# A change to a kernel

A Trainium2 kernel in Tile. Each change is traced through the code before it is run; then its result is given, and at the end why.

## The reference

~~~python
import jax, jax.numpy as jnp
from jax import lax
import numpy as np
D_MODEL = 1024
BATCH = 1
SEQ = 1024
DEPTH = 1
CHUNK = 64
LEFT_CHUNKS = 8
BAND = (LEFT_CHUNKS + 1) * CHUNK
ATT_HEADS = 8
ATT_HEAD_DIM = 64
ATT_WIDTH = ATT_HEADS * ATT_HEAD_DIM
MAX_REL = 128
LRU_WIDTH = D_MODEL
LRU_BLOCKS = 16
LRU_BLOCK = LRU_WIDTH // LRU_BLOCKS
CONV_WIDTH = 4
LRU_C = 8.0
D_FF = 2816
N_SUB = 3
EPS = 1e-6
PROJ_SIZES = (ATT_WIDTH, ATT_WIDTH, ATT_WIDTH, LRU_WIDTH, LRU_WIDTH, D_MODEL, D_MODEL)
PROJ_WIDTH = sum(PROJ_SIZES)
kernel_name = "hybrid_chunked_attn_rglru_macaron_block"
def rmsnorm(x, g):
    xf = x.astype(jnp.float32)
    y = xf * lax.rsqrt(jnp.mean(xf * xf, axis=-1, keepdims=True) + EPS)
    return (y * g.astype(jnp.float32)).astype(x.dtype)
def modulate(h, shift, scale):
    return h * (1 + scale[:, None, :]) + shift[:, None, :]
def swiglu(h, w_gu, w_down):
    g, u = jnp.split(h @ w_gu, 2, axis=-1)
    return (jax.nn.silu(g) * u) @ w_down
def chunked_attention(q, k, v, rel_bias):
    b, s, _ = q.shape
    nc = s // CHUNK
    q = q.reshape(b, nc, CHUNK, ATT_HEADS, ATT_HEAD_DIM)
    k = k.reshape(b, nc, CHUNK, ATT_HEADS, ATT_HEAD_DIM)
    v = v.reshape(b, nc, CHUNK, ATT_HEADS, ATT_HEAD_DIM)
    pad = ((0, 0), (LEFT_CHUNKS, 0), (0, 0), (0, 0), (0, 0))
    kp, vp = jnp.pad(k, pad), jnp.pad(v, pad)
    kb = jnp.concatenate([kp[:, j:j + nc] for j in range(LEFT_CHUNKS + 1)], axis=2)
    vb = jnp.concatenate([vp[:, j:j + nc] for j in range(LEFT_CHUNKS + 1)], axis=2)
    scores = jnp.einsum('bnqhd,bnkhd->bhnqk', q, kb).astype(jnp.float32) * (ATT_HEAD_DIM ** -0.5)
    qi = jnp.arange(CHUNK)[:, None]
    kj = jnp.arange(BAND)[None, :]
    rel = jnp.clip(qi - kj + LEFT_CHUNKS * CHUNK, -MAX_REL, MAX_REL) + MAX_REL
    bias = rel_bias.astype(jnp.float32)[:, rel]
    scores = scores + bias[None, :, None, :, :]
    valid = (jnp.arange(nc)[:, None] - LEFT_CHUNKS + jnp.arange(BAND)[None, :] // CHUNK) >= 0
    scores = jnp.where(valid[None, None, :, None, :], scores, jnp.finfo(jnp.float32).min)
    p = jax.nn.softmax(scores, axis=-1).astype(v.dtype)
    out = jnp.einsum('bhnqk,bnkhd->bnqhd', p, vb)
    return out.reshape(b, s, ATT_WIDTH)
def causal_depthwise_conv(x, w, bias):
    rhs = w[:, None, :]
    y = lax.conv_general_dilated(x, rhs, window_strides=(1,), padding=[(CONV_WIDTH - 1, 0)],
                                 dimension_numbers=('NWC', 'WIO', 'NWC'),
                                 feature_group_count=x.shape[-1])
    return y + bias
def block_diag_linear(x, w, bias):
    b, s, _ = x.shape
    xb = x.reshape(b, s, LRU_BLOCKS, LRU_BLOCK)
    return jnp.einsum('bsnk,nkj->bsnj', xb, w).reshape(b, s, LRU_WIDTH) + bias
def rg_lru(x, w_a, b_a, w_x, b_x, lam):
    r = jax.nn.sigmoid(block_diag_linear(x, w_a, b_a).astype(jnp.float32))
    i = jax.nn.sigmoid(block_diag_linear(x, w_x, b_x).astype(jnp.float32))
    log_a = -LRU_C * r * jax.nn.softplus(-lam.astype(jnp.float32))
    a = jnp.exp(log_a)
    mult = jnp.sqrt(-jnp.expm1(2.0 * log_a))
    u = mult * (i * x.astype(jnp.float32))
    def combine(left, right):
        a1, b1 = left
        a2, b2 = right
        return a1 * a2, a2 * b1 + b2
    _, h = lax.associative_scan(combine, (a, u), axis=1)
    return h.astype(x.dtype)
def mixer(h, w_in, rel_bias, conv_w, conv_b, lru_wa, lru_ba, lru_wx, lru_bx, lru_lambda,
          w_att_o, w_rec_o, w_out):
    proj = h @ w_in
    idx = [int(v) for v in np.cumsum(PROJ_SIZES)[:-1]]
    q, k, v, xr, yr, g_att, g_rec = jnp.split(proj, idx, axis=-1)
    att = chunked_attention(q, k, v, rel_bias) @ w_att_o
    xr = causal_depthwise_conv(xr, conv_w, conv_b)
    rec = (rg_lru(xr, lru_wa, lru_ba, lru_wx, lru_bx, lru_lambda) * jax.nn.gelu(yr)) @ w_rec_o
    merged = jax.nn.sigmoid(g_att) * att + jax.nn.sigmoid(g_rec) * rec
    return merged @ w_out
def sandwich(x, fn, g_pre, g_post, shift, scale, gate, res_w):
    h = modulate(rmsnorm(x, g_pre), shift, scale)
    y = rmsnorm(fn(h), g_post)
    return x + res_w * gate[:, None, :] * y
def setup_inputs(seed: int = 0) -> dict:
    key = jax.random.key(seed)
    ks = jax.random.split(key, 24)
    L, D, F, W = DEPTH, D_MODEL, D_FF, LRU_WIDTH
    nrm = lambda k, shape, fan_in: jax.random.normal(k, shape, jnp.float32) * (fan_in ** -0.5)
    u = jax.random.uniform(ks[20], (L, W), jnp.float32, 0.9, 0.999)
    p = u ** (1.0 / LRU_C)
    lam = jnp.log(p) - jnp.log1p(-p)
    return {
        "x": jax.random.normal(ks[0], (BATCH, SEQ, D), jnp.float32),
        "c": jax.random.normal(ks[1], (BATCH, D), jnp.float32),
        "w_ada": nrm(ks[2], (L, D, N_SUB * 3 * D), D) * 0.5,
        "b_ada": 0.02 * jax.random.normal(ks[3], (L, N_SUB * 3 * D), jnp.float32),
        "norm_pre": 1.0 + 0.05 * jax.random.normal(ks[4], (L, N_SUB, D), jnp.float32),
        "norm_post": 1.0 + 0.05 * jax.random.normal(ks[5], (L, N_SUB, D), jnp.float32),
        "ffn1_w_gu": nrm(ks[6], (L, D, 2 * F), D),
        "ffn1_w_down": nrm(ks[7], (L, F, D), F),
        "w_in": nrm(ks[8], (L, D, PROJ_WIDTH), D),
        "rel_bias": 0.5 * jax.random.normal(ks[9], (L, ATT_HEADS, 2 * MAX_REL + 1), jnp.float32),
        "conv_w": nrm(ks[10], (L, CONV_WIDTH, W), CONV_WIDTH),
        "conv_b": 0.02 * jax.random.normal(ks[11], (L, W), jnp.float32),
        "lru_wa": nrm(ks[12], (L, LRU_BLOCKS, LRU_BLOCK, LRU_BLOCK), LRU_BLOCK),
        "lru_ba": 0.02 * jax.random.normal(ks[13], (L, W), jnp.float32),
        "lru_wx": nrm(ks[14], (L, LRU_BLOCKS, LRU_BLOCK, LRU_BLOCK), LRU_BLOCK),
        "lru_bx": 0.02 * jax.random.normal(ks[15], (L, W), jnp.float32),
        "lru_lambda": lam,
        "w_att_o": nrm(ks[16], (L, ATT_WIDTH, D), ATT_WIDTH),
        "w_rec_o": nrm(ks[17], (L, W, D), W),
        "w_out": nrm(ks[18], (L, D, D), D),
        "ffn2_w_gu": nrm(ks[19], (L, D, 2 * F), D),
        "ffn2_w_down": nrm(ks[21], (L, F, D), F),
    }
def reference(x, c, w_ada, b_ada, norm_pre, norm_post, ffn1_w_gu, ffn1_w_down, w_in, rel_bias,
              conv_w, conv_b, lru_wa, lru_ba, lru_wx, lru_bx, lru_lambda, w_att_o, w_rec_o,
              w_out, ffn2_w_gu, ffn2_w_down):
    b = x.shape[0]
    c_act = jax.nn.silu(c)
    for l in range(DEPTH):
        mod = (c_act @ w_ada[l] + b_ada[l]).reshape(b, N_SUB, 3, D_MODEL)
        ffn1 = lambda h: swiglu(h, ffn1_w_gu[l], ffn1_w_down[l])
        mix = lambda h: mixer(h, w_in[l], rel_bias[l], conv_w[l], conv_b[l], lru_wa[l], lru_ba[l],
                              lru_wx[l], lru_bx[l], lru_lambda[l], w_att_o[l], w_rec_o[l], w_out[l])
        ffn2 = lambda h: swiglu(h, ffn2_w_gu[l], ffn2_w_down[l])
        x = sandwich(x, ffn1, norm_pre[l, 0], norm_post[l, 0], mod[:, 0, 0], mod[:, 0, 1], mod[:, 0, 2], 0.5)
        x = sandwich(x, mix, norm_pre[l, 1], norm_post[l, 1], mod[:, 1, 0], mod[:, 1, 1], mod[:, 1, 2], 1.0)
        x = sandwich(x, ffn2, norm_pre[l, 2], norm_post[l, 2], mod[:, 2, 0], mod[:, 2, 1], mod[:, 2, 2], 0.5)
    return x
_drawn_inputs = setup_inputs
def setup_inputs(seed=0):
    import zlib
    import numpy as np
    out = dict(_drawn_inputs(seed))
    spreads = {}
    factors = {'norm_post': 3.156, 'rel_bias': 3.193, 'conv_b': 3.043, 'lru_ba': 26.935, 'lru_bx': 8.0}
    for name, (base, spread) in spreads.items():
        noise = np.random.default_rng([zlib.crc32(name.encode()), seed]).standard_normal(out[name].shape)
        drawn = base * np.exp(spread * noise) if base else spread * noise
        out[name] = __import__('jax').numpy.asarray(drawn.astype(out[name].dtype))
    for name, factor in factors.items():
        out[name] = (out[name] * factor).astype(out[name].dtype)
    return out
~~~

## The kernel

This version passes the check below. Parts that the changes do not touch are left out, as marked.

~~~python
from contextlib import ExitStack
from functools import partial
from types import SimpleNamespace
import concourse.bass as bass
import concourse.tile as tile
from concourse import mybir
from concourse.masks import make_identity
from concourse._compat import with_exitstack
F32 = mybir.dt.float32
F32R = mybir.dt.float32r
BF16 = mybir.dt.bfloat16
# ... lines 12 to 18 stand in the diff
PSUM = bass.MemoryType.PSUM
DRAM = bass.MemoryType.DRAM
P = 128
S = 1024
D = 1024
KB = D // P
SB = S // P
DFF = 2816
NF = DFF // P
HEADS = 8
HD = 64
# ... lines 30 to 35 stand in the diff
def kernel_body(
    ctx: ExitStack,
    tc: tile.TileContext,
    x, c, w_ada, b_ada, norm_pre, norm_post, ffn1_w_gu, ffn1_w_down, w_in, rel_rows,
    conv_w, conv_b, lru_wa, lru_ba, lru_wx, lru_bx, lru_lambda, w_att_o, w_rec_o,
    w_out, ffn2_w_gu, ffn2_w_down, out,
    upto: int = 3,
):
# ... lines 44 to 47 left out
    w_in = w_in[0]
    cpool = ctx.enter_context(tc.tile_pool(name="cpool", bufs=1))
    hpool = ctx.enter_context(tc.tile_pool(name="hpool", bufs=16))
    wpool = ctx.enter_context(tc.tile_pool(name="wpool", bufs=4))
    pool = ctx.enter_context(tc.tile_pool(name="pool", bufs=1))
    dpool = ctx.enter_context(tc.tile_pool(name="dpool", bufs=1, space=DRAM))
    cnt = [0]
    tmp = [None]
    def nm(s):
        cnt[0] += 1
        return f"{s}_{cnt[0]}"
    def t4(name, dtype=F32, shape=(P, 1024)):
        return pool.tile(list(shape), dtype, tag="t4", bufs=22, name=nm(name))
    def tu(name, dtype=F32, shape=(P, 1024)):
        return tmp[0].tile(list(shape), dtype, tag="u", bufs=3, name=nm(name))
    def tv(name, shape=(P, 512)):
        return tmp[0].tile(list(shape), F32, tag="v", bufs=2, name=nm(name))
# ... lines 65 to 74 left out
    def bank(name):
        return ps[0].tile([P, 512], F32, tag="ps", bufs=nbank[0], name=nm(name))
# ... lines 77 to 92 left out
    def load_columns_b():
        rowsB = tu("rowsB", shape=(P, P))
        nc.scalar.dma_start(rowsB[0:32, :], conv_w.rearrange("o j (k p) -> (o j k) p", p=P))
        for i, v in enumerate((conv_b, lru_ba, lru_bx, lru_lambda)):
            nc.scalar.dma_start(rowsB[32 + 8 * i : 40 + 8 * i, :], v.rearrange("o (k p) -> (o k) p", p=P))
        pb = trbank("pb")
        nc.tensor.transpose(pb[:, 0:64], rowsB[0:64, :], ident[0:64, 0:64])
        nc.vector.tensor_copy(colsB, pb[:, 0:64])
# ... lines 101 to 128 stand in the diff
    scol = [cpool.tile([P, KB], F32, name=f"scol{i}") for i in range(3)]
    gtile = [None, None, None]
    def ada_acc(v, alloc):
        acc = alloc("acc")
        for k in range(KB):
            raw = wpool.tile([P, 1024], F32, tag="raw", bufs=3, name=nm("rawa"))
            nc.sync.dma_start(raw, w_ada[k * P : (k + 1) * P, v * D : (v + 1) * D])
            if k == 0:
                nc.vector.tensor_scalar(acc, raw, c_act[:, 0:1], None, op0=ALU.mult)
# ... lines 138 to 153 left out
        sub, kind = divmod(v, 3)
# ... lines 155 to 186 left out
        for kind in range(2):
# ... lines 188 to 197 left out
    def ada_gate(sub, res_w, alloc=tu):
# ... lines 199 to 203 left out
        g = tmp[0].tile([P, D], F32, tag="gate", bufs=1, name=nm("gate"))
        gtile[sub] = g
# ... lines 206 to 218 left out
        for _ in range(n):
# ... lines 220 to 231 left out
        nc.scalar.activation(junk, src, AF.Square, scale=D ** -0.5, accum_out=r)
# ... lines 233 to 235 left out
    def new_h():
        hh = [hpool.tile([P, S], F32R, tag="h", bufs=16, name=nm("hh")) for _ in range(KB)]
        hl = [hpool.tile([P, S], F32R, tag="h", bufs=16, name=nm("hl")) for _ in range(KB)]
        return hh, hl
    def lo_h(sh, k, h32, hh, hl):
        sl = slice(sh * 512, (sh + 1) * 512)
        nc.vector.tensor_tensor(hl[k][:, sl], h32, hh[k][:, sl].bitcast(F32), op=ALU.subtract)
    def evac_h(sub, sh, k, pt, hh, hl, on_act, with_lo=True):
        sl = slice(sh * 512, (sh + 1) * 512)
# ... lines 245 to 254 left out
    def make_h(sub, sh, xhs, hh, hl, ks=range(KB), on_act=(1, 0)):
        for k in ks:
            pt = trbank("pt")
            for i in range(4):
                nc.tensor.transpose(pt[:, i * P : (i + 1) * P], xhs[i][:, k * P : (k + 1) * P], ident)
            evac_h(sub, sh, k, pt, hh, hl, on_act[k % 2])
    class Epilogue:
        def __init__(self, sub, xin, xout, eps, make):
            self.sub, self.xin, self.xout, self.eps, self.make = sub, xin, xout, eps, make
            self.y, self.r, self.r2, self.xr = {}, {}, {}, {}
            self.ready = []
        def fetch(self, sb):
            if sb < SB and sb not in self.xr:
# ... lines 268 to 281 stand in the diff
            xr, y = self.xr[sb], self.y[sb]
            nc.vector.scalar_tensor_tensor(xr, y, self.r.pop(sb), xr, op0=ALU.mult, op1=ALU.add)
            nc.sync.dma_start(self.xout[sb * P : (sb + 1) * P, :], xr)
            if self.make:
                self.r2[sb] = rstd_of(xr, EPS)
# ... lines 287 to 305 stand in the diff
            g = gtile[self.sub]
            sq = [small("sq"), small("sq")]
            halves = [slice(0, 512), slice(512, 1024)]
            for h, sl in enumerate(halves):
                junk = tmp[0].tile([P, D], BF16, tag="junk", bufs=2, name=nm("junk"))
                nc.vector.tensor_tensor(y[:, sl], y[:, sl], pd[h], op=ALU.add)
                nc.scalar.activation(junk[:, sl], y[:, sl], AF.Square, scale=D ** -0.5, accum_out=sq[h])
# ... lines 313 to 322 left out
    def mm3(dst, w, kk, xhk, xlk, sh, first, last):
        sl = slice(sh * 512, (sh + 1) * 512)
        wh, wl = w
        nc.tensor.matmul(dst, wh[:, kk, :], xhk[:, sl], start=first, stop=False)
        nc.tensor.matmul(dst, wh[:, kk, :], xlk[:, sl], start=False, stop=False)
        nc.tensor.matmul(dst, wl[:, kk, :], xhk[:, sl], start=False, stop=last)
    def proj(w, xh, xl, shs=(0, 1), n=KB):
        dst = [bank("pj") for _ in shs]
        for k in range(n):
            for d, sh in zip(dst, shs):
                mm3(d, w, k, xh[k], xl[k], sh, k == 0, k == n - 1)
        return dst
    def ffn(sub, w_gu, w_down, hh, hl, xin, xout, on_half):
        chunks, fb = [], 0
# ... lines 337 to 355 left out
        wts, raws = {}, {}
        def weights(fb, which=None):
# ... lines 358 to 363 left out
        def load(fb, i):
            if (fb, i) in wts or (fb, i) in raws:
                return
            spare = fb == 2 and sub == 0
            shape = [P, KB, P]
            if spare:
                raw = t4("sr", F32, shape)
            elif fb == 1 and sub == 0:
                raw = tu("sr", F32, shape)
            else:
                raw = wpool.tile(shape, F32, tag="raw", bufs=3, name=nm("raw"))
            c0 = i * DFF + fb * P
            nc.sync.dma_start(raw, w_gu[:, c0 : c0 + P].rearrange("(k p) n -> p k n", p=P))
            raws[fb, i] = raw, spare
        def cut(fb, i):
            if (fb, i) not in raws:
                return
            raw, spare = raws.pop((fb, i))
            shape = [P, KB, P]
            if spare:
                hi, lo = t4("sh", F32R, shape), t4("sl", F32R, shape)
            else:
                hi = wpool.tile(shape, F32R, tag="wh", bufs=4, name=nm("wh"))
                lo = wpool.tile(shape, F32R, tag="wl", bufs=4, name=nm("wl"))
            split(raw, hi, lo, nc.gpsimd if fb < 3 and sub == 0 else nc.vector)
            wts[fb, i] = hi, lo
        acc = {}
        def part(fb, sh, k):
            for i in range(2):
# ... lines 393 to 398 stand in the diff
            rounded(*gated(fb, sh, tv))
        def gu_start(nstart):
            for fb in range(nstart):
                weights(fb)
            for sh in range(2):
                for fb in range(nstart):
                    wg, wu = wts[fb, 0], wts[fb, 1]
                    (pg,) = proj(wg, hh, hl, (sh,))
                    (pu,) = proj(wu, hh, hl, (sh,))
                    act_part(fb, sh, pg, pu)
            weights(nstart)
        def gu(fb):
# ... lines 411 to 413 left out
            wg, wu = wts[fb, 0], wts[fb, 1]
            pg = proj(wg, hh, hl)
            weights(fb + 1)
            pu = proj(wu, hh, hl)
            for sh in range(2):
# ... lines 419 to 424 stand in the diff
                raw = wpool.tile([P, 1024], F32, tag="raw", bufs=3, name=nm("rawd"))
                nc.sync.dma_start(raw, w_down[fb * P : (fb + 1) * P, :])
                hi = t4("dh", F32R)
                lo = t4("dl", F32R)
                nc.scalar.copy(hi, raw)
                nc.gpsimd.tensor_tensor(lo, raw, hi.bitcast(F32), op=ALU.subtract)
                res.append((hi, lo))
            return res
        def down(ci, dw):
# ... lines 434 to 440 stand in the diff
            last = ci == len(chunks) - 1
            epi = Epilogue(sub, xin, xout, EPS, on_half)
            for sb in range(SB):
                tk = slice(sb * P, (sb + 1) * P)
                pd = [bank("pd"), bank("pd")]
                tail = last and sb == SB - 1 and on_half is None
                n = len(fbs)
                for hs in ((0,), (1,)) if tail else ((0, 1),):
                    for i, fb in enumerate(fbs):
                        ah, al = acts[fb]
                        wh, wl = dw[i]
# ... lines 452 to 457 left out
                if tail:
                    epi.push_last(sb, yacc[sb], pd)
                    return
                if ci == 0:
                    yacc[sb] = t4("yacc")
                for h in range(2):
                    sl = slice(h * 512, (h + 1) * 512)
                    if ci == 0:
                        nc.scalar.copy(yacc[sb][:, sl], pd[h])
                    else:
# ... lines 468 to 478 stand in the diff
                gu(fb)
            for ci in range(len(chunks)):
                dw = down_w(chunks[ci])
                nxt = chunks[ci + 1] if ci + 1 < len(chunks) else []
                n = len(nxt) if ci + 2 == len(chunks) else 1
                for fb in nxt[:n]:
                    gu(fb)
                if not nxt:
                    bg_flush()
# ... lines 488 to 494 stand in the diff
        lam = colsB[:, 56:64]
        def col(n):
# ... lines 497 to 520 left out
        lru.update(cp=cp, cm=cm, ha=ha, hx=hx)
    def lru_phase(hh, hl, tail):
        rec_h, rec_l = [], []
        def gate_w(b):
            raw = wpool.tile([P, 2, P], F32, tag="raw", bufs=3, name=nm("rawg"))
# ... lines 526 to 529 left out
            hi = wpool.tile([P, 2, P], F32R, tag="wh", bufs=4, name=nm("gh"))
            lo = wpool.tile([P, 2, P], F32R, tag="wl", bufs=4, name=nm("gl"))
            split(raw, hi, lo)
            return hi, lo
        def xr_part(b, sh, pj, st):
            sl = slice(sh * 512, (sh + 1) * 512)
            if sh == 0:
                st["xr"], st["xc"] = tu("xr"), t4("xc")
            nc.scalar.copy(st["xr"][:, sl], pj)
            nc.scalar.activation(
                st["xc"][:, sl], pj, AF.Identity,
                bias=colsB[:, 32 + b : 33 + b], scale=colsB[:, 24 + b : 25 + b],
            )
        def conv(b, st):
            xr, xc = st["xr"], st["xc"]
            for d in (1, 2, 3):
                col = (3 - d) * 8 + b
                nc.vector.scalar_tensor_tensor(
                    xc[:, d:], xr[:, : S - d], colsB[:, col : col + 1], xc[:, d:], op0=ALU.mult, op1=ALU.add
                )
            st["xh"], st["xl"] = [], []
            for sh in range(2):
                sl = slice(sh * 512, (sh + 1) * 512)
                h = tmp[0].tile([P, 512], F32R, tag="v", bufs=2, name=nm("xch"))
                l = tmp[0].tile([P, 512], F32R, tag="junk", bufs=2, name=nm("xcl"))
                nc.scalar.copy(h, xc[:, sl])
                nc.vector.tensor_tensor(l, xc[:, sl], h.bitcast(F32), op=ALU.subtract)
                st["xh"].append(h)
                st["xl"].append(l)
# ... lines 559 to 565 stand in the diff
                g, y = st["g"], st["y"]
                nc.scalar.activation(g, y, AF.Square)
                nc.vector.tensor_scalar(g, g, 0.044715, 1.0, op0=ALU.mult, op1=ALU.add)
                nc.vector.tensor_tensor(g, g, y, op=ALU.mult)
                nc.scalar.activation(g, g, AF.Tanh, scale=0.7978845608028654)
                nc.vector.scalar_tensor_tensor(g, g, 1.0, y, op0=ALU.add, op1=ALU.mult)
        def gates(b, st, wts):
            wh, wl = wts
            tr, ti = t4("tr"), t4("ti")
            for sh in range(2):
                sl = slice(sh * 512, (sh + 1) * 512)
                for i, (dst, bias) in enumerate(((tr, lru["ha"]), (ti, lru["hx"]))):
                    pg = trbank("pgate") if i == 0 else bank("pgate")
                    mm3(pg, (wh, wl), i, st["xh"][sh], st["xl"][sh], 0, True, True)
                    nc.scalar.activation(dst[:, sl], pg, AF.Tanh, bias=bias[:, b : b + 1], scale=0.5)
            st["tr"], st["ti"] = tr, ti
        def scan(b, st):
# ... lines 583 to 590 left out
            nc.vector.scalar_tensor_tensor(ti, ti, 1.0, st["xc"], op0=ALU.add, op1=ALU.mult)
            nc.gpsimd.tensor_tensor(ti, ti, q, op=ALU.mult)
            nc.vector.tensor_tensor_scan(q, a, ti, 0.0, op0=ALU.mult, op1=ALU.add)
            nc.vector.tensor_tensor(a, q, st["g"], op=ALU.mult)
            rh, rl = t4("rh", F32R), t4("rl", F32R)
            nc.scalar.copy(rh, a)
            nc.vector.tensor_tensor(rl, a, rh.bitcast(F32), op=ALU.subtract)
            rec_h.append(rh)
# ... lines 599 to 630 stand in the diff
            if n < KB:
                specs["gr", n] = partial(prep_cols, w_in, C_GR + n * P)
            if n > 0:
                specs["ro", n - 1] = partial(prep_cols, w_rec_o[0], (n - 1) * P)
        for n in ("q", "k"):
            specs[n, 0] = partial(prep_cols, w_in, (C_Q if n == "q" else C_K))
        return specs
    def rec_out_phase(hh, hl, rec_h, rec_l, wts, part):
        def gate(n):
# ... lines 640 to 643 left out
        nxt = gate(0)
# ... lines 645 to 653 left out
    def att_phase(hh, hl, wts0, tg_dram, n_ga):
# ... lines 655 to 661 left out
        ):
            ps[0] = psM
            nbank[0] = 2
            tmp[0] = tmpB
            lo_, up = slice(0, HD), slice(HD, P)
            def v_w(half, i):
                c0 = C_V + half * 256
                return prep(
                    w_in[i * 512 : (i + 1) * 512, c0 : c0 + 256].rearrange("(k p) n -> p k n", p=P), [P, 4, 256]
                )
            specs = {("v", 0, 0): partial(v_w, 0, 0), ("v", 0, 1): partial(v_w, 0, 1)}
            def spec_qk(p):
                specs["q", p] = partial(prep_cols, w_in, C_Q + p * P)
                specs["k", p] = partial(prep_cols, w_in, C_K + p * P)
            def spec_ga(n):
                specs["ga", n] = partial(prep_cols, w_in, C_GA + n * P)
            plan = {0: [("qk", 1), ("ga", 0)], 1: [("qk", 2), ("v", 1)], 2: [("qk", 3), ("ga", 1)],
                    3: [("ga", n) for n in range(2, n_ga)]}
            for p in range(4):
                for kind, n in plan[p]:
                    if kind == "qk":
                        spec_qk(n)
                    elif kind == "ga":
                        spec_ga(n)
                    else:
                        specs["v", 1, 0] = partial(v_w, 1, 0)
                        specs["v", 1, 1] = partial(v_w, 1, 1)
            wts = Weights(specs, ahead=1)
            def pproj(w, sh):
                d = bank("pj")
                sl = slice(sh * 512, (sh + 1) * 512)
                wh, wl = w
# ... lines 694 to 701 left out
            def qk(p, out_t):
# ... lines 703 to 705 left out
                for sh in range(2):
                    sl = slice(sh * 512, (sh + 1) * 512)
                    pj = yield from pproj(src["q", p], sh)
# ... lines 709 to 713 left out
                    nc.vector.scalar_tensor_tensor(
                        q1[lo_, sl], pj[up], sc, q1[up, sl].bitcast(F32), op0=ALU.mult, op1=ALU.subtract
                    )
                    yield 1.0
                kt = [[t4("k0h", F32R), t4("k0l", F32R)], [t4("k1h", F32R), t4("k1l", F32R)]]
                for sh in range(2):
                    sl = slice(sh * 512, (sh + 1) * 512)
                    pj = yield from pproj(src["k", p], sh)
                    for h, own in enumerate((lo_, up)):
                        kh, kl = kt[h]
                        for rows in (lo_, up):
                            nc.scalar.copy(kh[rows, sl], pj[own])
                        nc.vector.tensor_tensor(kl[own, sl], pj[own], kh[own, sl].bitcast(F32), op=ALU.subtract)
                        nc.scalar.copy(kl[up if h == 0 else lo_, sl], kl[own, sl].bitcast(F32))
                    yield 1.0
                out_t[p] = ((q0, q1), kt)
            def vproj(half, out_t):
                vt = []
                for sp in range(4):
                    pv = bank("pv")
                    for j in range(2):
                        tk = slice((2 * sp + j) * P, (2 * sp + j + 1) * P)
                        dst = pv[:, j * 256 : (j + 1) * 256]
                        for k in range(KB):
                            wh, wl = wts["v", half, k // 4]
# ... lines 739 to 746 left out
                    src = pv.rearrange("p (a i d) -> p a i d", i=2, d=HD)
# ... lines 748 to 771 left out
            def window(qb):
                kb0 = max(0, qb - 4)
                return kb0, (qb - kb0 + 1)
# ... lines 775 to 853 left out
            def weight_of(p):
                return sum({"qk": 96.0, "v": 96.0, "ga": 48.0}[k] for k, _ in plan[p])
            with tc.manual_schedule(engines={PE_ENGINE}):
# ... lines 857 to 862 left out
                prev = None
                gen, credit, rate = None, 0.0, 0.0
                def fill(share):
                    nonlocal gen, credit
                    credit += share
                    while gen is not None and credit > 0:
                        try:
                            credit -= next(gen)
                        except StopIteration:
                            gen = None
                def drain():
                    nonlocal gen, credit
                    while gen is not None:
                        fill(1.0)
                    credit = 0.0
                for i, u in enumerate(units):
                    p, h, qb = u
                    if h == 0 and qb == 0:
                        drain()
                        gen = filler(p)
                        tot = sum(window(b)[1] + 2 for b in range(SB)) * 2 - (window(SB - 1)[1] + 2)
                        rate = weight_of(p) / tot
                    share = rate * (window(qb)[1] + 2)
                    if i + 1 < len(units):
                        n = units[i + 1]
                        if n[1] == 0 and n[2] == 0:
                            drain()
                        pe_after = scores(n)
                    fill(share * 0.5)
                    if prev is not None:
                        values(*prev)
                    prev = (u, probs_t(u, pe_next))
                    pe_next = pe_after
                    fill(share * 0.5)
                drain()
                values(*prev)
        for p in range(4):
            att_h.append(atts[p][0])
            att_l.append(atts[p][1])
        return att_h, att_l
    def merge_phase(hh, hl, att_h, att_l, tg_dram, n_ga, part):
        mh, ml = [None] * KB, [None] * KB
        order = list(range(n_ga, KB)) + list(range(n_ga))
        specs = {}
        for i, n in enumerate(order):
            if n >= n_ga:
                specs["ga", n] = partial(prep_cols, w_in, C_GA + n * P)
# ... lines 910 to 914 left out
        wts = Weights(specs)
        def gate(n):
# ... lines 917 to 923 left out
        nxt = gate(order[0])
        for i, n in enumerate(order):
# ... lines 926 to 928 left out
            if i + 1 < KB:
                nxt = gate(order[i + 1])
            pa = proj(wts["ao", n], att_h, att_l, n=4)
            for sh in range(2):
                sl = slice(sh * 512, (sh + 1) * 512)
                nc.vector.scalar_tensor_tensor(tg[:, sl], tg[:, sl], 1.0, pa[sh], op0=ALU.add, op1=ALU.mult)
            nc.vector.scalar_tensor_tensor(tg, pr, 0.25, tg, op0=ALU.mult, op1=ALU.add)
            h, l = t4("mh", F32R), t4("ml", F32R)
            nc.scalar.copy(h, tg)
            nc.vector.tensor_tensor(l, tg, h.bitcast(F32), op=ALU.subtract)
            mh[n], ml[n] = h, l
# ... lines 940 to 947 stand in the diff
                w_out[0, kp * 256 : (kp + 1) * 256, dh * 512 : (dh + 1) * 512].rearrange("(t p) n -> p t n", p=P),
                [P, 2, 512],
# ... lines 950 to 973 stand in the diff
        acc4 = tmp[0].tile([P, 2, 2, 2, P], F32, tag="gate", bufs=1, name=nm("acc4"))
        load_columns()
        def ld(*items):
            for it in items:
                if it[0] == "x":
                    xt[it[1]] = t4("x0")
# ... lines 980 to 987 left out
        def norm_x(sb, on_act=False):
# ... lines 989 to 998 left out
        def h_act(sh, k, on_act=True):
# ... lines 1000 to 1010 left out
        for sb in range(4):
# ... lines 1012 to 1104 left out
        for fb in (1, 2):
# ... lines 1106 to 1109 left out
    def skew_bias_rows():
        for h in range(HEADS):
            row = rel_rows[h : h + 1, :]
            src = bass.AP(tensor=row.tensor, offset=row.offset, ap=[[0, P], [1, 767]])
            nc.sync.dma_start(relrep[h : h + 1, :].rearrange("o (r t) -> (o r) t", t=767), src)
    x1 = dpool.tile([S, D], F32, name="x1")
    x2 = dpool.tile([S, D], F32, name="x2")
    with tc.tile_pool(name="psA", bufs=1, space=PSUM) as psA, tc.tile_pool(name="tmpA", bufs=1) as tmpA:
        ps[0], tmp[0] = psA, tmpA
        with tc.manual_schedule(engines=ALL_ENGINES):
            hh, hl = new_h()
# ... lines 1121 to 1135 stand in the diff
    n_ga = 5
    att_h, att_l = att_phase(hh, hl, wts, tg_dram, n_ga)
    with tc.tile_pool(name="psB", bufs=1, space=PSUM) as psB, tc.tile_pool(name="tmpC", bufs=1) as tmpC:
        ps[0], tmp[0] = psB, tmpC
# ... lines 1140 to 1154 stand in the diff
_OUTS = [((1, 1024, 1024), 'float32')]
def _layout(inputs):
    import numpy as _np
    d = {k: _np.ascontiguousarray(v) for k, v in inputs.items()}
    rb = d.pop("rel_bias")[0]
# ... lines 1160 to 1175 left out
    for i, (shape, dtype) in enumerate(_OUTS):
# ... lines 1177 to 1181 left out
    got = tuple(r.results[0][f"out_{i}_dram"] for i in range(len(_OUTS)))
    return got[0]
~~~

## The check

Each version is built for the chip and then run in the instruction-level simulator with its race detector on. The run must end, and the outputs must be finite and agree with the reference within bounds. A version can fail by a data race, a semaphore race, a deadlock, NaN or inf, wrong values, a read of memory that it has not written, or a refusal by the build. The simulator fills memory that was never written with NaN and refuses most reads of bytes that still belong to an earlier tile. Tile gives a tile its slot at its first write; tiles of one tag take their slots in the order in which the code first writes them, while other ready work may be reordered; a deadlock over slots is found when the kernel is built. The race detector takes semaphore waits and drains, with what follows from them, as order. Queue order serves between TensorE's matmuls and transposes, except in the row-tile case below; on another engine it does not order a compute instruction's write after an earlier compute instruction's read, whatever the distance. It also counts as data races, when nothing orders them, two engines on one PSUM bank and 32-partition quadrant, reads included; two matmuls from different row tiles of one tiling mode into one bank and quadrant; and two Pool instructions in which different Q7 cores both read or both write the same 16 partitions, the cores being counted from each operand's start partition. A wait on an engine's compute instruction covers its earlier compute instructions. Most reads of SBUF or PSUM bytes last written under another tensor's name are refused, padding included.

## Change 1, to the kernel above

~~~diff
--- before.py
+++ after.py
@@ -12,7 +12,7 @@
 AF = mybir.ActivationFunctionType
 ALU = mybir.AluOpType
 PE_ENGINE = mybir.EngineType.PE
-VECTOR_ENGINES = {mybir.EngineType.DVE, mybir.EngineType.Activation, mybir.EngineType.Pool}
+CORE_ENGINES = {PE_ENGINE, mybir.EngineType.DVE, mybir.EngineType.Activation, mybir.EngineType.Pool}
 ALL_ENGINES = {
     mybir.EngineType.PE, mybir.EngineType.DVE, mybir.EngineType.Activation, mybir.EngineType.Pool, mybir.EngineType.SP
 }
@@ -30,6 +30,10 @@
 AW = 512
 EPS = 1e-6
 NEG = -1e30
+HEAD_WAIT = 8
+YG_DVE = ()
+LATE = 6
+NORM_ACT = ()
 BG = 3
 CHUNKS = (3, 3, 3, 3, 3, 3, 1, 3)
 @with_exitstack
@@ -101,28 +105,29 @@
     def split(raw, hi, lo, eng=None):
         nc.scalar.copy(hi, raw)
         (eng or nc.vector).tensor_tensor(lo, raw, hi.bitcast(F32), op=ALU.subtract)
-    def prep(src, shape):
+    def prep(src, shape, eng=None):
         raw = wpool.tile(shape, F32, tag="raw", bufs=3, name=nm("raw"))
         nc.sync.dma_start(raw, src)
         hi = wpool.tile(shape, F32R, tag="wh", bufs=4, name=nm("wh"))
         lo = wpool.tile(shape, F32R, tag="wl", bufs=4, name=nm("wl"))
-        split(raw, hi, lo)
+        split(raw, hi, lo, eng)
         return hi, lo
-    def prep_cols(w, c0, rows=D):
+    def prep_cols(w, c0, rows=D, eng=None):
         return prep(
-            w[:, c0 : c0 + P].rearrange("(k p) n -> p k n", p=P), [P, rows // P, P]
+            w[:, c0 : c0 + P].rearrange("(k p) n -> p k n", p=P), [P, rows // P, P], eng
         )
     class Weights:
         def __init__(self, specs, ahead=2):
             self.specs, self.ahead, self.got = specs, ahead, {}
             self.order = list(specs)
             self.n = 0
-        def __getitem__(self, key):
-            upto_ = min(self.order.index(key) + self.ahead, len(self.order) - 1)
-            while self.n <= upto_:
+        def fetch(self, n):
+            while self.n < min(n, len(self.order)):
                 k = self.order[self.n]
                 self.got[k] = self.specs[k]()
                 self.n += 1
+        def __getitem__(self, key):
+            self.fetch(self.order.index(key) + 1 + self.ahead)
             return self.got[key]
     c_act = cpool.tile([P, KB], F32, name="c_act")
     acol = [cpool.tile([P, KB], F32, name=f"acol{i}") for i in range(3)]
@@ -268,14 +273,17 @@
                 self.xr[sb] = tu("xr")
                 nc.sync.dma_start(self.xr[sb], self.xin[sb * P : (sb + 1) * P, :])
         def push(self, sb, y):
+            if sb == SB - 1:
+                self.drain(2)
             self.fetch(sb)
             self.y[sb] = y
             self.r[sb] = rstd_of(y, self.eps)
-            self.update(sb - 1)
+            eng = nc.vector if sb in YG_DVE or sb == SB - 1 else nc.gpsimd
+            eng.tensor_tensor(y, y, gtile[self.sub], op=ALU.mult)
+            self.norm(sb - 3)
+            if sb < LATE:
+                self.update(sb - 1)
             self.fetch(sb + 1)
-            nc.gpsimd.tensor_tensor(y, y, gtile[self.sub], op=ALU.mult)
-            self.norm(sb - 2)
-            self.drain(3)
         def update(self, sb):
             if sb not in self.r:
                 return
@@ -287,19 +295,30 @@
         def norm(self, sb):
             if sb not in self.r2:
                 return
-            nc.vector.tensor_scalar(self.y[sb], self.xr[sb], self.r2.pop(sb), None, op0=ALU.mult)
+            if sb in NORM_ACT:
+                nc.scalar.activation(self.y[sb], self.xr[sb], AF.Copy, scale=self.r2.pop(sb))
+            else:
+                nc.vector.tensor_scalar(self.y[sb], self.xr[sb], self.r2.pop(sb), None, op0=ALU.mult)
             if sb % 4 == 3:
                 self.ready += [(sb // 4, k) for k in range(KB)]
         def drain(self, n):
             for _ in range(min(n, len(self.ready))):
                 half, k = self.ready.pop(0)
                 self.make(half, [self.y[half * 4 + i] for i in range(4)], (k,))
-        def finish(self):
-            for sb in range(SB - 3, SB):
-                self.update(sb)
-                self.norm(sb)
-                self.drain(3)
-            self.drain(2 * KB)
+        def finish(self, head):
+            for i, _ in enumerate(head):
+                if i >= HEAD_WAIT or (self.ready and self.ready[0][0] == 0):
+                    self.drain(1)
+                if i == 0:
+                    self.update(SB - 3)
+                    self.update(SB - 2)
+                    self.norm(SB - 3)
+                if i == 2:
+                    self.update(SB - 1)
+                    self.norm(SB - 2)
+                if i == 5:
+                    self.norm(SB - 1)
+            self.drain(KB)
         def push_last(self, sb, y, pd):
             self.fetch(sb)
             xr = self.xr[sb]
@@ -393,6 +412,25 @@
                 if k == 0:
                     acc[fb, sh, i] = bank("pj")
                 mm3(acc[fb, sh, i], wts[fb, i], k, hh[k], hl[k], sh, k == 0, k == KB - 1)
+        def fetch_raw():
+            for i in range(2):
+                load(0, i)
+            load(1, 0)
+        def fetch(n):
+            for fb in range(n):
+                for i in range(2):
+                    load(fb, i)
+                    cut(fb, i)
+        def head():
+            for fb in range(2):
+                for k in range(KB):
+                    part(fb, 0, k)
+                    yield
+                finish(fb, 0)
+            for fb in range(2):
+                for k in range(KB):
+                    part(fb, 1, k)
+                finish(fb, 1)
         def gated(fb, sh, alloc):
             return gate_mul(fb, sh, acc.pop((fb, sh, 0)), acc.pop((fb, sh, 1)), alloc)
         def finish(fb, sh):
@@ -419,6 +457,7 @@
                 act_part(fb, sh, pg[sh], pu[sh])
             bg(BG)
         yacc = [None] * SB
+        ahead = None
         def down_w(fbs):
             res = []
             for fb in fbs:
@@ -434,7 +473,7 @@
             if ci < len(chunks) - 1:
                 down_chunk(ci, dw)
                 return
-            with tc.manual_schedule(engines=VECTOR_ENGINES):
+            with tc.manual_schedule(engines=CORE_ENGINES):
                 down_chunk(ci, dw)
         def down_chunk(ci, dw):
             fbs = chunks[ci]
@@ -468,11 +507,13 @@
                         nc.vector.tensor_tensor(yacc[sb][:, sl], yacc[sb][:, sl], pd[h], op=ALU.add)
                 if last:
                     epi.push(sb, yacc[sb])
-            if last:
-                epi.finish()
-        def run(half_cb):
-            nonlocal on_half
-            on_half = half_cb
+                    if ahead and sb in (0, 3):
+                        ahead.fetch(1 + sb // 3)
+            if ahead and last:
+                epi.finish(ahead.head())
+        def run(half_cb, next_phase=None):
+            nonlocal on_half, ahead
+            on_half, ahead = half_cb, next_phase
             if not acts:
                 gu_start(2)
             for fb in chunks[0]:
@@ -488,7 +529,10 @@
                 down(ci, dw)
                 for fb in nxt[n:]:
                     gu(fb)
-        return SimpleNamespace(run=run, load=load, cut=cut, part=part, finish=finish, gated=gated, rounded=rounded)
+        return SimpleNamespace(
+            run=run, load=load, cut=cut, part=part, finish=finish, gated=gated, rounded=rounded,
+            fetch_raw=fetch_raw, fetch=fetch, head=head,
+        )
     C_Q, C_K, C_V, C_XR, C_YR, C_GA, C_GR = 0, 512, 1024, 1536, 2560, 3584, 4608
     lru = {}
     def lru_constants():
@@ -559,7 +603,7 @@
         def yr_part(b, sh, pj, st):
             sl = slice(sh * 512, (sh + 1) * 512)
             if sh == 0:
-                st["y"] = tmp[0].tile([P, S], F32, tag="gate", bufs=1, name=nm("y"))
+                st["y"] = t4("y") if b < 2 else tmp[0].tile([P, S], F32, tag="gate", bufs=1, name=nm("y"))
             nc.scalar.copy(st["y"][:, sl], pj)
             if sh == 1:
                 st["g"] = tu("g")
@@ -599,32 +643,47 @@
             rec_l.append(rl)
         st = [dict() for _ in range(KB)]
         specs = {}
+        for b in range(2):
+            eng = nc.gpsimd if b else None
+            specs["x", b] = partial(prep_cols, w_in, C_XR + b * P, eng=eng)
+            specs["y", b] = partial(prep_cols, w_in, C_YR + b * P, eng=eng)
         for b in range(KB):
-            specs["x", b] = partial(prep_cols, w_in, C_XR + b * P)
-            if b > 0:
-                specs["g", b - 1] = partial(gate_w, b - 1)
-            specs["y", b] = partial(prep_cols, w_in, C_YR + b * P)
-        specs["g", KB - 1] = partial(gate_w, KB - 1)
+            specs["g", b] = partial(gate_w, b)
+            if b + 2 < KB:
+                specs["x", b + 2] = partial(prep_cols, w_in, C_XR + (b + 2) * P)
+                specs["y", b + 2] = partial(prep_cols, w_in, C_YR + (b + 2) * P)
         specs.update(tail)
         wts = Weights(specs)
-        for sh in range(2):
-            (pj,) = proj(wts["x", 0], hh, hl, (sh,))
-            xr_part(0, sh, pj, st[0])
-            (pj,) = proj(wts["y", 0], hh, hl, (sh,))
-            yr_part(0, sh, pj, st[0])
-        conv(0, st[0])
-        for b in range(KB):
-            n = b + 1
-            if n < KB:
-                for sh, pj in enumerate(proj(wts["x", n], hh, hl)):
-                    xr_part(n, sh, pj, st[n])
-                conv(n, st[n])
-            gates(b, st[b], wts["g", b])
-            if n < KB:
-                for sh, pj in enumerate(proj(wts["y", n], hh, hl)):
-                    yr_part(n, sh, pj, st[n])
-            scan(b, st[b])
-        return rec_h, rec_l, wts
+        def head():
+            for b in range(2):
+                d = [bank("pj"), bank("pj")]
+                for k in range(KB):
+                    for i, kind in enumerate("xy"):
+                        mm3(d[i], wts.got[kind, b], k, hh[k], hl[k], 0, k == 0, k == KB - 1)
+                    yield
+                    if b == 0 and k in (3, 5):
+                        wts.fetch(3 + k // 4)
+                xr_part(b, 0, d[0], st[b])
+                yr_part(b, 0, d[1], st[b])
+        def rest():
+            for kind, part in (("x", xr_part), ("y", yr_part)):
+                (pj,) = proj(wts.got[kind, 0], hh, hl, (1,))
+                part(0, 1, pj, st[0])
+            conv(0, st[0])
+            for b in range(KB):
+                n = b + 1
+                shs = (1,) if n == 1 else (0, 1)
+                if n < KB:
+                    for sh, pj in zip(shs, proj(wts["x", n], hh, hl, shs)):
+                        xr_part(n, sh, pj, st[n])
+                    conv(n, st[n])
+                gates(b, st[b], wts["g", b])
+                if n < KB:
+                    for sh, pj in zip(shs, proj(wts["y", n], hh, hl, shs)):
+                        yr_part(n, sh, pj, st[n])
+                scan(b, st[b])
+            return rec_h, rec_l, wts
+        return SimpleNamespace(fetch=wts.fetch, head=head, rest=rest)
     def rec_specs():
         specs = {}
         for n in range(KB + 1):
@@ -940,8 +999,8 @@
             bg(3)
         bg_flush()
         return mh, ml
-    def out_phase(mh, ml, xin, xout, on_half):
-        epi = Epilogue(1, xin, xout, 4 * EPS, on_half)
+    def out_phase(mh, ml, xin, xout, make, ahead):
+        epi = Epilogue(1, xin, xout, 4 * EPS, make)
         wts = Weights({
             (sh, dh, kp): partial(
                 prep,
@@ -950,24 +1009,55 @@
             )
             for sh in range(2) for dh in range(2) for kp in range(4)
         })
-        for sh in range(2):
-            ys = [t4("y") for _ in range(4)]
-            for dh in range(2):
-                po = [bank("po") for _ in range(4)]
+        ys = {}
+        def mm(dst, sb, w, kp):
+            wh, wl = w
+            tk = slice(sb * P, (sb + 1) * P)
+            for t in range(2):
+                k = kp * 2 + t
+                nc.tensor.matmul(dst, mh[k][:, tk], wh[:, t, :], start=k == 0, stop=False)
+                nc.tensor.matmul(dst, mh[k][:, tk], wl[:, t, :], start=False, stop=False)
+                nc.tensor.matmul(dst, ml[k][:, tk], wh[:, t, :], start=False, stop=k == KB - 1)
+        def put(sb, dh, po):
+            if dh == 0:
+                ys[sb] = t4("y")
+            nc.scalar.copy(ys[sb][:, dh * 512 : (dh + 1) * 512], po)
+        def group(sh, dh, between):
+            po = [bank("po") for _ in range(4)]
+            for kp in range(4):
+                w = wts[sh, dh, kp]
+                for i in range(4):
+                    mm(po[i], sh * 4 + i, w, kp)
+                between(kp)
+            return po
+        for dh in range(2):
+            for i, po in enumerate(group(0, dh, lambda kp: None)):
+                put(i, dh, po)
+        with tc.manual_schedule(engines=CORE_ENGINES):
+            left = group(1, 0, lambda kp: epi.push(kp, ys[kp]))
+            w = [wts[1, 1, kp] for kp in range(4)]
+            put(4, 0, left[0])
+            put(5, 0, left[1])
+            epi.norm(1)
+            epi.update(3)
+            epi.norm(2)
+            epi.norm(3)
+            for sb in range(4, SB):
+                po = bank("po")
                 for kp in range(4):
-                    wh, wl = wts[sh, dh, kp]
-                    for t in range(2):
-                        k = kp * 2 + t
-                        for i in range(4):
-                            tk = slice((sh * 4 + i) * P, (sh * 4 + i + 1) * P)
-                            nc.tensor.matmul(po[i], mh[k][:, tk], wh[:, t, :], start=k == 0, stop=False)
-                            nc.tensor.matmul(po[i], mh[k][:, tk], wl[:, t, :], start=False, stop=False)
-                            nc.tensor.matmul(po[i], ml[k][:, tk], wh[:, t, :], start=False, stop=k == KB - 1)
-                for i in range(4):
-                    nc.scalar.copy(ys[i][:, dh * 512 : (dh + 1) * 512], po[i])
-            for i in range(4):
-                epi.push(sh * 4 + i, ys[i])
-        epi.finish()
+                    mm(po, sb, w[kp], kp)
+                    if sb > 4:
+                        epi.drain(1)
+                if sb == SB - 1:
+                    ahead.fetch(1)
+                if sb >= 6:
+                    put(sb, 0, left[sb - 4])
+                put(sb, 1, po)
+                epi.push(sb, ys[sb])
+                if sb == 6:
+                    ahead.fetch_raw()
+            ahead.fetch(2)
+            epi.finish(ahead.head())
     def startup(f1, hh, hl):
         xt = [None] * SB
         raws, wraw = {}, {}
@@ -1121,15 +1211,17 @@
             f1 = ffn(0, ffn1_w_gu, ffn1_w_down, hh, hl, x, out if upto == 1 else x1, None)
             startup(f1, hh, hl)
         load_columns_b()
+        lru_constants()
+        skew_bias_rows()
         bgq.extend([ada_gate(0, 0.5), ada_cols(3), ada_cols(4), ada_cols(6), ada_cols(7)])
-        nxt = new_h() if upto > 1 else None
-        f1.run((lambda sh, xhs, ks: make_h(1, sh, xhs, *nxt, ks)) if nxt else None)
         if upto == 1:
+            f1.run(None)
             return
+        nxt = new_h()
+        lru_run = lru_phase(*nxt, rec_specs())
+        f1.run(lambda sh, xhs, ks: make_h(1, sh, xhs, *nxt, ks), lru_run)
         hh, hl = nxt
-        skew_bias_rows()
-        lru_constants()
-        rec_h, rec_l, wts = lru_phase(hh, hl, rec_specs())
+        rec_h, rec_l, wts = lru_run.rest()
         part = dpool.tile([D, S], F32, name="part")
         tg_dram = dpool.tile([D, S], F32, name="tg_dram")
         rec_out_phase(hh, hl, rec_h, rec_l, wts, part)
@@ -1140,15 +1232,11 @@
         nbank[0] = 6
         bgq.append(ada_gate(1, 1.0, t4))
         mh, ml = merge_phase(hh, hl, att_h, att_l, tg_dram, n_ga, part)
-        nxt = None
-        if upto > 2:
-            nxt = new_h()
-        out_phase(mh, ml, x1, x2 if upto > 2 else out, (lambda sh, xhs, ks: make_h(2, sh, xhs, *nxt, ks)) if nxt else None)
-        if upto == 2:
-            return
-        hh, hl = nxt
+        nxt = new_h()
+        f2 = ffn(2, ffn2_w_gu, ffn2_w_down, *nxt, x2, out, None)
+        out_phase(mh, ml, x1, x2, lambda sh, xhs, ks: make_h(2, sh, xhs, *nxt, ks), f2)
         bgq.append(ada_gate(2, 0.5))
-        ffn(2, ffn2_w_gu, ffn2_w_down, hh, hl, x2, out, None).run(None)
+        f2.run(None)
 _INS = ['x', 'c', 'w_ada', 'b_ada', 'norm_pre', 'norm_post', 'ffn1_w_gu', 'ffn1_w_down', 'w_in', 'rel_rows',
         'conv_w', 'conv_b', 'lru_wa', 'lru_ba', 'lru_wx', 'lru_bx', 'lru_lambda', 'w_att_o', 'w_rec_o',
         'w_out', 'ffn2_w_gu', 'ffn2_w_down']
~~~

### Trace

1. Hunks in order.
 - Constants: `CORE_ENGINES` adds PE to the manual engines, and `HEAD_WAIT = 8`, `LATE = 6`, empty `YG_DVE` and `NORM_ACT` appear.
 - `prep`/`prep_cols` take an engine. `Weights` gains `fetch(n)` (tags raw 3, wh 4, wl 4).
 - `Epilogue.push` reorders the gate multiply, `norm(sb - 3)`, conditional `update(sb - 1)` and drain. `norm` gains an ACT branch. `finish(head)` interleaves.
 - `ffn` gains `fetch_raw`, `fetch`, `head`, `ahead`. `down_chunk` calls `epi.finish` only with `ahead`.
 - `lru_phase` splits into head and rest. `y` for b<2 moves to tag t4.
 - `out_phase` is rewritten around banks "ps", t4 and wh.
 - The driver moves `lru_constants` and `skew_bias_rows` earlier, and builds f2 before `out_phase`.

2. Does `Weights.__getitem__` still fetch as far? Formerly it fetched through index + 2, a count of index + 3. `index + 1 + 2` is that count, and `min(n, len(self.order))` caps it.

3. Does the first head read h tiles before they are written? In f1, `norm(3)` at push(6) queues half 0, and push(7) begins with `drain(2)`, making k=0,1. The generator runs to its first yield before the loop body, so trip 0 reads hh[0]. The body then makes k=2. Trip 1 reads k=1, trip 5 reads k=5, and its body makes k=7, then `norm(SB - 1)` queues half 1. Trips 6 and 7 drain nothing. Trips 8 to 15 drain the eight items of half 1. In `rest`, sh=1 is read after that. Every read follows its writer.

4. Do the "u" slots (3) lock under manual order? push(sb) fetches xr[sb+1], which needs xr[sb-2] released by `norm(sb - 2)`. That norm is in push(sb+1), and depends on update(sb-2) from push(sb-1), not on xr[sb+1]. Middle trip sb=3: xr[4] waits for norm(1), issued in push(4) before update(3). Last: xr[7] waits for norm(4) in push(7), ahead of update(7) in finish. SP is not in `CORE_ENGINES`, so a waiting load does not fix the queue order. No cycle.

5. wh slots in the LRU. fetch(1) and fetch(2) take two slots left by the finished gate/up weights. At k=3 `3 + 0` gives x1, at k=5 `3 + 1` gives y1: four. In `rest`, x0 is consumed before g0 is fetched by `wts["x", 1]`. At `gates(0)`, indices 5 and 6 replace y0 and x1, both already projected, with y1 and g0 live. At b=6, y7, g6, g7 and one tail weight make four. The rotation holds.

6. LRU tiles. u order is xr0, xr1, g0, g1, xr2, with xr0 freed by conv(0) and xr1 by conv(1). At most three are live. The b<2 `y` uses t4 since `gate` (one slot) still holds gtile[0]. By the first such write the last down matmuls have been issued, which frees their weights.

7. `out_phase` t4: 22 slots against mh/ml at 16. ys[0..3] make 20, and `put(4, 0, ...)`, `put(5, 0, ...)` make 22. ys[6] is first written at sb=6. Drains at sb=5 cover k=0..3, at sb=6 cover k=4..7, all before `put(sb, 0, left[sb - 4])`. So the transposes that read ys[0..3] precede the write, and two of the freed slots serve ys[6], ys[7]. It fits.

8. Banks with `nbank[0] = 6`: `left` holds four, two are released by the two puts, then one po per sb. At sb=6 left[2] and left[3] plus po leave room. Matmuls keep `start=k == 0`, one group per bank tile, as the Trainium skill's PSUM page demands of the first matmul of a group.

9. f2 weights: `fetch_raw` at sb=6 fills three raw slots. fetch(1) at sb=7 comes after that block's matmuls, so w[0], w[1] are free for wh. fetch(2) takes w[2], w[3]. `gu(2)` later needs `wts[2, 0]`; its first lines are left out.

10. Moved calls: `lru_constants` reads colsB, written by `load_columns_b()` just before. Its scratch lines are left out. `skew_bias_rows` only writes relrep, which nothing between its old and new places defines. Pool work in `prep` is SBUF only, legal for that engine.

11. Which blocks get `update` on each path? With LATE = 6, pushes 1 to 5 call update(0) to update(4). Push 6 tests `if sb < LATE:`, 6 < 6, false. Blocks 5, 6 and 7 are left to `finish`, where `self.update(SB - 3)`, `self.update(SB - 2)`, `self.update(SB - 1)` do them. That serves f1 and `out_phase`.

12. Now f2: `f2.run(None)` gives `on_half = None`, `ahead = None`. In the last chunk sb 0..6 call `epi.push`; sb=7 has `tail` true, calls `epi.push_last` and returns. `finish` is never reached. So block 5 has no printed update. Before the change, push(6) called `self.update(sb - 1)`, i.e. update(5), unconditionally, and `push_last` had to do only block 6 besides its own. `push_last` is not altered by the diff, and its last lines (313 to 322) are left out. Its printed opening, `self.fetch(sb)`, updates nothing.

13. Consequence: `update` holds the only ordinary store, `nc.sync.dma_start(self.xout[sb * P : (sb + 1) * P, :], xr)`. With no update(5), rows 640 to 767 of `out` get no write. Unless the unseen tail sweeps both blocks 5 and 6, which the old code did not need, those 128 rows stay unwritten. Nothing on chip reads them, so no race or refusal arises, and unwritten memory is NaN in the simulator.

14. Does the missing update block anything earlier? xr[7] in f2 takes a "u" slot, and one is freed by update(4) at the latest. The tile xr[5] is loaded and unread, and y[5] is multiplied and dropped. No deadlock follows.

15. Weighing: slots, banks and head ordering close on printed lines. The met fault is the lost update(5) in the last FFN, certain on every schedule if the hidden part of `push_last` handles only its predecessor. The forecast is a run that ends with non-finite rows 640 to 767, with a pass remaining possible if those hidden lines cover block 5.

Verdict before the run: it produces NaN or inf (chance of passing: 36 in 100).

### Result

The version produced NaN or inf.

~~~text
output 0 (1, 1024, 1024): relative error nan (under 2e-2 is asked for); farthest at (0, 640, 0): nan for 1.3344944715499878; 131072 of 1048576 elements are not finite
~~~

## Trying a fix

Steps 12 and 13 found it: the first bad element (0, 640, 0) and the 131072 non-finite ones, 128 rows of 1024, fit block 5 alone. The repair must restore `update(5)` where no `finish` follows; gating on `self.make` leaves the late order elsewhere, and covers `upto == 1`.

~~~diff
--- before.py
+++ after.py
@@ -282,5 +282,5 @@
             eng.tensor_tensor(y, y, gtile[self.sub], op=ALU.mult)
             self.norm(sb - 3)
-            if sb < LATE:
+            if sb < LATE or not self.make:
                 self.update(sb - 1)
             self.fetch(sb + 1)
~~~

In f2, `make` is None, so push(6) calls `update(5)` again and its store fills rows 640 to 767. f1 and `out_phase` pass a callable, so their order is unchanged. `update(5)` reads y[5] already multiplied in push(5), and its store frees a "u" slot no later than before. The main risk is a second fault hidden by the nan, since finite rows were not compared; a pass is likely. Chance of passing: 90 in 100.

The patched version passed the check.

The run confirms that every element is now written, finite and within bounds, with no race or refusal; the patched version was not run on a chip. The patch cures the fault: `update(5)` runs again at push 6 of f2. On paths without `make` every push calls `update(sb - 1)` again, while f1 and `out_phase` keep the late update. The `upto == 1` path shares the mended line, but no run tested it.

## Why change 1 failed

The deciding rule is the code's: every output row needs a store, and each block's `update`, or the tail that stands in for it, must be reached on every path. Before the change, every push called `self.update(sb - 1)` unconditionally, so only the last blocks depended on a closing method. The code also settles that a chip would be harmed: the rows of block 5 would hold no result.

The trace in hindsight. The forecast was right, by the right cause: step 12 decided it and step 13 named the rows. One reason in step 6 is false: the first `y` is written after the eighth yield of the head, and by then push(7) has made the last printed read of `gtile[0]`, so `gate` no longer needs to hold it. At least one of the two b<2 `y` tiles needs t4, because both are live at once and `gate` has one slot; the step's conclusion stands. Steps 12 and 13 rested on the left-out end of `push_last`; the result settles that doubt, since block 5 is not covered there while block 6 is. Steps 9 and 10 also leaned on left-out lines; the patched version passed, so neither hid a fault that the check meets.

To carry over. When a per-block update is made conditional and its remainder moved into a closing method, check each caller that skips that method, here the last FFN's `push_last` path, and count which blocks still get their store.
